# A change to a kernel

A Trainium2 kernel in Tile. Each change is traced through the code before it is run; then its result is given, and at the end why.

## The inputs

From the reference program:

~~~python
D_MODEL = 2048
BATCH = 1
SEQ = 256
DEPTH = 1
N_MIXERS = 2
N_A_LAYERS = (DEPTH + N_MIXERS - 1) // N_MIXERS
N_B_LAYERS = DEPTH // N_MIXERS
HGRN_EXPAND = 128
HGRN_HEADS = D_MODEL // HGRN_EXPAND
HGRN_KEY_DIM = HGRN_HEADS * HGRN_EXPAND
HGRN_HEAD_V = D_MODEL // HGRN_HEADS
CHUNK = 64
CONV_WIDTH = 3
FFN_DIM = 5632
EPS = 1e-6
kernel_name = "bidir_hgrn2_shortconv_convffn_hybrid"
_drawn_inputs = setup_inputs
def setup_inputs(seed: int = 0) -> dict:
    key = jax.random.key(seed)
    ks = jax.random.split(key, 16)
    D, K, F = D_MODEL, HGRN_KEY_DIM, FFN_DIM
    nrm = lambda k, shape, scale: jax.random.normal(k, shape, jnp.float32) * scale
    return {
        "x": nrm(ks[0], (BATCH, SEQ, D), 1.0),
        "hgrn_w_in": nrm(ks[1], (N_A_LAYERS, D, 3 * K + 2 * D), D ** -0.5),
        "hgrn_w_out": nrm(ks[2], (N_A_LAYERS, D, D), D ** -0.5),
        "hgrn_gnorm": 1.0 + nrm(ks[3], (N_A_LAYERS, HGRN_HEAD_V), 0.02),
        "hgrn_lower_bounds": nrm(ks[4], (2, N_A_LAYERS, K), 1.0),
        "sconv_w_in": nrm(ks[5], (N_B_LAYERS, D, 3 * D), D ** -0.5),
        "sconv_w_conv": nrm(ks[6], (N_B_LAYERS, CONV_WIDTH, D), CONV_WIDTH ** -0.5),
        "sconv_w_out": nrm(ks[7], (N_B_LAYERS, D, D), D ** -0.5),
        "ffn_w_in": nrm(ks[8], (DEPTH, D, 2 * F), D ** -0.5),
        "ffn_w_conv": nrm(ks[9], (DEPTH, CONV_WIDTH, 2 * F), CONV_WIDTH ** -0.5),
        "ffn_w_out": nrm(ks[10], (DEPTH, F, D), F ** -0.5),
        "norm_pre_mix": 1.0 + nrm(ks[11], (DEPTH, D), 0.02),
        "norm_post_mix": 1.0 + nrm(ks[12], (DEPTH, D), 0.02),
        "norm_pre_ffn": 1.0 + nrm(ks[13], (DEPTH, D), 0.02),
        "norm_post_ffn": 1.0 + nrm(ks[14], (DEPTH, D), 0.02),
    }
def setup_inputs(seed=0):
    import zlib
    import numpy as np
    out = dict(_drawn_inputs(seed))
    spreads = {}
    factors = {'hgrn_gnorm': 3.392, 'norm_post_mix': 3.532, 'norm_pre_ffn': 3.352, 'norm_post_ffn': 4.829}
    for name, (base, spread) in spreads.items():
        noise = np.random.default_rng([zlib.crc32(name.encode()), seed]).standard_normal(out[name].shape)
        drawn = base * np.exp(spread * noise) if base else spread * noise
        out[name] = __import__('jax').numpy.asarray(drawn.astype(out[name].dtype))
    for name, factor in factors.items():
        out[name] = (out[name] * factor).astype(out[name].dtype)
    return out
~~~

## The kernel

This version passes the check below.

~~~python
from collections import deque
from contextlib import ExitStack
import numpy as np
import concourse.bass as bass
import concourse.tile as tile
from concourse import mybir
from concourse._compat import with_exitstack
from concourse.masks import make_identity
F32 = mybir.dt.float32
F32R = mybir.dt.float32r
U8 = mybir.dt.uint8
AF = mybir.ActivationFunctionType
ALU = mybir.AluOpType
AX = mybir.AxisListType
P = 128
T = 256
D = 2048
KT = D // P
NH = 16
HG = 4
NG = NH // HG
FF = 5632
FT = FF // P
NJ = FF // 512
EPS = 1e-6
NLEV = 7
LOOK = 3
WARM = 18
ORDER = [(s, g) for g in range(NG - 1) for s in "qfbgv"][:-1]
ORDER += [("q", NG - 1), ("f", NG - 1), ("b", NG - 1), ("v", NG - 2), ("g", NG - 1), ("v", NG - 1)]
C_PRE = 0
C_PREF = C_PRE + KT
C_GN = C_PREF + KT
C_LB = C_GN + 1
C_CW = C_LB + 2 * NH
C_END = C_CW + 3 * 2 * FT
@with_exitstack
def encoder_layer(
    ctx: ExitStack,
    tc: tile.TileContext,
    x: bass.AP,
    w_in: bass.AP,
    w_o: bass.AP,
    w_up: bass.AP,
    w_dn: bass.AP,
    par: bass.AP,
    post: bass.AP,
    masks: bass.AP,
    out: bass.AP,
):
    nc = tc.nc
    V, S, G = nc.vector, nc.scalar, nc.gpsimd
    def pool(stack, name, bufs=1, **kw):
        return stack.enter_context(tc.tile_pool(name=name, bufs=bufs, **kw))
    const = pool(ctx, "const")
    small = pool(ctx, "small")
    wraw = pool(ctx, "wraw", 3)
    wspl = pool(ctx, "wspl", 4)
    astack = ExitStack()
    acts = pool(astack, "acts", side="right")
    ps_g = pool(ctx, "ps_g", 6, space=bass.MemoryType.PSUM)
    ps_t = pool(ctx, "ps_t", 2, space=bass.MemoryType.PSUM)
    def stile(n, name):
        return small.tile([P, n], F32, name=name, tag=name)
    prm = const.tile([P, C_END], F32, name="prm")
    ident = const.tile([P, P], F32, name="ident")
    mneg = const.tile([P, 2 * HG], F32, name="mneg")
    r1 = const.tile([P, T], F32, name="rt", tag="rt")
    x_v = x.rearrange("(m p) d -> p m d", p=P)
    out_v = out.rearrange("(m p) d -> p m d", p=P)
    chunks = []
    chunks += [(w_in, 4 * "qfbvg".index(s) + g, 4) for s, g in ORDER]
    chunks += [(w_o, n, 4) for n in range(4)]
    C_UP = len(chunks)
    chunks += [(w_up, c, 4) for j in range(NJ) for c in (j, NJ + j)]
    chunks += [(w_dn, n, NJ) for n in range(4)]
    subs = [(ci, s) for ci, (_, _, nkg) in enumerate(chunks) for s in range(2 * nkg)]
    raws, parts = {}, {}
    at = {"prep": 0, "use": 0, "chunk": 0, "load": 0}
    soon, later, extra = deque(), deque(), []
    def step():
        if soon or later:
            (soon or later).popleft()()
    def load(pieces=1):
        ci, s = subs[at["load"]]
        wd, c, _ = chunks[ci]
        raw = wraw.tile([P, 4, 512], F32, name="raw", tag="raw")
        src = wd[c, s // 2].rearrange("p (k n) -> p k n", n=512)
        w = 4 // pieces
        raws[ci, s // 2] = raw
        at["load"] += 2
        for i in range(pieces):
            nc.sync.dma_start(raw[:, w * i : w * i + w], src[:, w * i : w * i + w])
            yield
    def prep(upto):
        while at["prep"] < min(upto, len(subs)):
            i = at["prep"]
            if at["load"] <= i:
                list(load())
            ci, s = subs[i]
            src = raws[ci, s // 2][:, 2 * (s % 2) : 2 * (s % 2) + 2, :]
            pl, sfx = (extra[0], str(s)) if ci == C_UP - 1 and s >= 2 * chunks[ci][2] - 4 else (wspl, "")
            hi = pl.tile([P, 2, 512], F32R, name="whi", tag="whi" + sfx)
            lo = pl.tile([P, 2, 512], F32R, name="wlo", tag="wlo" + sfx)
            for j in [slice(0, 1), slice(1, 2)] if i == 0 else [slice(0, 2)]:
                S.copy(hi[:, j], src[:, j])
                V.tensor_tensor(lo[:, j], src[:, j], hi[:, j].bitcast(F32), op=ALU.subtract)
            parts[ci, s] = (hi, lo)
            at["prep"] += 1
    nop = lambda: None
    def flush():
        while soon or later:
            step()
    def gemm(xx, order="plain", need=None, pre=None, mid=None):
        ci = at["chunk"]
        at["chunk"] += 1
        nsub = 2 * chunks[ci][2]
        base = subs.index((ci, 0))
        both = lambda r: [(s, m) for s in r for m in range(2)]
        each = lambda r: [(s, m) for m in range(2) for s in r]
        if order == "plain":
            seq = both(range(nsub))
        elif order == "head":
            seq = each(range(4)) + both(range(4, nsub))
        else:
            seq = both(range(nsub - 4)) + each(range(nsub - 4, nsub))
        ps = [ps_g.tile([P, 512], F32, name="pg", tag="pg") for _ in range(2)]
        for s, m in seq:
            if s == need:
                flush()
            if pre and m == 0:
                pre(s)
            if order == "head" and s < 4:
                ahead = 4 + m * s
            elif order == "tail" and s >= nsub - 4 - LOOK:
                late = s - (nsub - 4)
                ahead = nsub + (min(0, 2 * late) if late < 0 else late + 1 if m == 0 else 4)
            else:
                ahead = s + (LOOK if ci else 1)
            prep(base + ahead)
            hi, lo = parts[ci, s]
            for j in range(2):
                k = 2 * s + j
                a, b = (xx[:, k, i, m * P : (m + 1) * P] for i in range(2))
                mm = nc.tensor.matmul(ps[m], a, hi[:, j, :], start=(k == 0), stop=False)
                if j == 0 and (order == "head" and s < 4 or order == "tail" and m == 1 and s >= nsub - 4):
                    tc.keep_in_program_order(mm)
                nc.tensor.matmul(ps[m], a, lo[:, j, :], start=False, stop=False)
                nc.tensor.matmul(ps[m], b, hi[:, j, :], start=False, stop=(k == 2 * nsub - 1))
            if m == 1 or order == "head" and s < 4:
                step()
            if mid and (s, m) == (nsub - 1, 0):
                mid(ps)
        return ps
    def gemm_t(xx, need=None, pre=None):
        ci = at["chunk"]
        at["chunk"] += 1
        nsub = 2 * chunks[ci][2]
        base = subs.index((ci, 0))
        ps = [ps_g.tile([P, 2, T], F32, name="pg", tag="pg") for _ in range(4)]
        for s in range(nsub):
            if s == need:
                flush()
            if pre:
                pre(s)
            prep(base + s + (LOOK if ci else 1))
            hi, lo = parts[ci, s]
            for n in range(4):
                cs = slice(n * P, (n + 1) * P)
                for j in range(2):
                    k = 2 * s + j
                    nc.tensor.matmul(ps[n], hi[:, j, cs], xx[:, k], start=(k == 0), stop=False)
                    last = k == 2 * nsub - 1
                    nc.tensor.matmul(ps[n][:, 0, :], lo[:, j, cs], xx[:, k, 0, :], start=False, stop=last)
            step()
        return ps
    def rsqrt_mean(dst, ss, n):
        V.tensor_scalar(dst, ss, 1.0 / n, EPS, op0=ALU.mult, op1=ALU.add)
        G.tensor_tensor(dst, dst, mneg[:, : dst.shape[1]], op=ALU.pow)
    def spread(rs, name):
        tp = ps_t.tile([P, 2, T], F32, name="tp", tag="tp")
        for m in range(2):
            a = rs[:, m : m + 1].broadcast_to([P, P])
            nc.tensor.matmul(tp[:, 0, m * P : (m + 1) * P], a, ident, start=True, stop=True)
        S.copy(name, tp[:, 0, :])
    def two_tiles(dst_fn, srcs, after=None):
        def one(i):
            tp = ps_t.tile([P, 2, T], F32, name="tp", tag="tp")
            for j in range(2):
                for m in range(2):
                    c0 = (2 * i + j) * P
                    nc.tensor.transpose(tp[:, j, m * P : (m + 1) * P], srcs[m][:, c0 : c0 + P], ident)
            dst_fn(i, tp)
            if i == 1 and after:
                after()
        soon.extend([lambda: one(0), lambda: one(1)])
    xx = acts.tile([P, KT, 2, T], F32R, name="xx", tag="xx")
    hstack = ExitStack()
    sstack = ExitStack()
    spool = pool(sstack, "start", side="right")
    xs = spool.tile([P, 2, D], F32, name="xs")
    def load_x(a, b):
        nc.sync.dma_start(xs[:, :, a:b], x_v[:, :, a:b])
    nc.sync.dma_start(prm[:, :C_CW], par[:, :C_CW])
    load_x(0, 256)
    first = load(4)
    next(first), next(first)
    load_x(256, 512)
    list(first)
    load_x(512, 1024)
    list(load(2))
    load_x(1024, 1536)
    load_x(1536, 2048)
    make_identity(nc, ident)
    G.memset(mneg, -0.5)
    def load_rest():
        nc.sync.dma_start(prm[:, C_CW:], par[:, C_CW:])
    warm = ps_t.tile([P, 2, T], F32, name="tp", tag="tp")
    for i in range(WARM):
        nc.tensor.transpose(warm[:, 0, :P], ident, ident)
    lbr = prm[:, C_LB : C_LB + 2 * NH].rearrange("p (n l) -> p n l", l=1)
    lmx, lex, lsm = (spool.tile([P, 2 * NH], F32, name=n) for n in ("lmx", "lex", "lsm"))
    lb, lb1 = stile(2 * NH, "lb"), stile(2 * NH, "lb1")
    V.tensor_reduce(lmx, lbr, axis=AX.X, op=ALU.max)
    V.tensor_tensor(lex, lbr.rearrange("p n l -> p (n l)"), lmx, op=ALU.subtract)
    S.activation(lex, lex, AF.Exp)
    V.tensor_reduce(lsm, lex.rearrange("p (n l) -> p n l", l=1), axis=AX.X, op=ALU.add)
    V.reciprocal(lsm, lsm)
    V.tensor_tensor(lex, lex, lsm, op=ALU.mult)
    V.tensor_tensor(lb, lex, lex, op=ALU.subtract)
    V.tensor_scalar(lb1, lb, -1.0, 1.0, op0=ALU.mult, op1=ALU.add)
    def split_x(k2):
        tp = ps_t.tile([P, 2, T], F32, name="tp", tag="tp")
        for j in range(2):
            k = 2 * k2 + j
            for m in range(2):
                nc.tensor.transpose(tp[:, j, m * P : (m + 1) * P], xs[:, m, k * P : (k + 1) * P], ident)
        for j in range(2):
            k = 2 * k2 + j
            w1 = prm[:, C_PRE + k : C_PRE + k + 1]
            S.activation(xx[:, k, 0, :], tp[:, j, :], AF.Copy, scale=w1)
        for j in range(2):
            k = 2 * k2 + j
            w1 = prm[:, C_PRE + k : C_PRE + k + 1]
            V.scalar_tensor_tensor(
                xx[:, k, 1, :], tp[:, j, :], w1, xx[:, k, 0, :].bitcast(F32), op0=ALU.mult, op1=ALU.subtract
            )
    ss1, rs1 = stile(8, "ss1"), stile(2, "rs1")
    def square_x(q):
        for m in range(2):
            jk = spool.tile([P, 512], F32, name="jk", tag="jk", bufs=2)
            i = 4 * m + q
            c = slice(q * 512, (q + 1) * 512)
            tc.keep_in_program_order(S.activation(jk, xs[:, m, c], AF.Square, accum_out=ss1[:, i : i + 1]))
    def mean_x():
        sx = stile(2, "sx")
        V.tensor_reduce(sx, ss1.rearrange("p (m q) -> p m q", q=4), axis=AX.X, op=ALU.add)
        rsqrt_mean(rs1, sx, D)
        soon.extend([nop, lambda: spread(rs1, r1)])
    split_x(0)
    split_x(1)
    ps0 = gemm_t(xx, pre=lambda s: split_x(s + 2) if 2 * s + 4 < KT else None)
    soon.extend([lambda q=q: square_x(q) for q in range(4)] + [mean_x])
    ps1 = gemm_t(xx)
    load_rest()
    sstack.close()
    opool = pool(hstack, "oacts", side="right")
    oo = opool.tile([P, KT, 2, T], F32R, name="oo")
    mk = opool.tile([P, NLEV - 1, P], U8, name="mk")
    nc.sync.dma_start(mk, masks.rearrange("p (l t) -> p l t", t=P))
    rstack = ExitStack()
    hp = pool(rstack, "hgrn")
    nat = pool(rstack, "nat", 2)
    nsub_h = 2 * HG
    def silu_nat(ps, m, dst):
        sg = nat.tile([P, 512], F32, name="sg", tag="sg")
        S.activation(sg, ps[m], AF.Sigmoid, scale=rs1[:, m : m + 1])
        V.scalar_tensor_tensor(dst, ps[m], rs1[:, m : m + 1], sg, op0=ALU.mult, op1=ALU.mult)
    st = {}
    def each_token(ps, dst, r):
        for i, p in enumerate(ps):
            z = dst[:, i, :]
            S.copy(z, p[:, 1, :])
            V.tensor_tensor(z, p[:, 0, :], z, op=ALU.add)
        V.tensor_tensor(dst, dst, r[:, None, :].broadcast_to([P, len(ps), T]), op=ALU.mult)
    def do_q(g):
        ps = gemm_t(xx) if g else ps0
        qT = hp.tile([P, HG, T], F32, name="qT", tag="qT")
        each_token(ps, qT, r1)
        sg = nat.tile([P, HG, T], F32, name="qn", tag="qn")
        S.activation(sg, qT, AF.Sigmoid)
        V.tensor_tensor(qT, qT, sg, op=ALU.mult)
        st["q", g] = qT
    def do_f(g, d):
        ps = gemm_t(xx) if g or d else ps1
        sn = nat.tile([P, HG, T], F32, name="qn", tag="qn")
        each_token(ps, sn, r1)
        S.activation(sn, sn, AF.Sigmoid)
        if d == 0:
            flush()
            st["f", g] = hp.tile([P, 2, HG, T], F32, name="f", tag="f")
            st["k", g] = hp.tile([P, 2, HG, T], F32, name="ks", tag="ks")
            st["d", g] = hp.tile([P, 2, HG, T], F32, name="qs", tag="qs")
        f, kk, qq = st["f", g][:, d], st["k", g][:, d], st["d", g][:, 1 - d]
        def put():
            for h in range(HG):
                c = d * NH + g * HG + h
                V.tensor_scalar(
                    f[:, h, :], sn[:, h, :], lb1[:, c : c + 1], lb[:, c : c + 1], op0=ALU.mult, op1=ALU.add
                )
        def rest():
            V.tensor_scalar(kk, f, -1.0, 1.0, op0=ALU.mult, op1=ALU.add)
            V.tensor_tensor(qq, st["q", g], f, op=ALU.mult)
        soon.extend([put, rest])
    def cut(t, off, dims):
        return bass.AP(t.tensor, t.offset + off, [list(t.ap[0])] + dims)
    def halves(t, m, c0=0, n=HG * T):
        return cut(t, c0, [[2 * m, n // (2 * m)], [HG * T + m, 2], [1, m]])
    def do_scores(g):
        q, ks, qs = st["q", g], st["k", g], st["d", g]
        Sd = hp.tile([P, nsub_h, P], F32, name="Sd", tag="Sd", bufs=2)
        So = [hp.tile([P, HG, P], F32, name="So", tag=f"So{d}", bufs=2) for d in range(2)]
        st["S", g] = (Sd, So)
        bp = [st["f", g]]
        kc = [None]
        def diag(i):
            if i == 0:
                kc[0] = hp.tile([P, HG, T], F32, name="kc", tag="kc")
                V.tensor_tensor(kc[0], ks[:, 0], ks[:, 1], op=ALU.add)
            sc = ps_t.tile([P, HG, P], F32, name="sc", tag="tp")
            for j in range(HG):
                h, b = (HG * i + j) // 2, (HG * i + j) % 2
                sl = slice(b * P, (b + 1) * P)
                nc.tensor.matmul(sc[:, j, :], kc[0][:, h, sl], q[:, h, sl], start=True, stop=True)
            V.tensor_tensor(
                Sd[:, HG * i : HG * i + HG, :], sc, ident[:, None, :].broadcast_to([P, HG, P]), op=ALU.mult
            )
            if i == 1:
                gather(1)
        def gather(m):
            kc[0] = hp.tile([P, HG, T], F32, name="kc", tag="kc")
            S.copy(kc[0].rearrange("p h (n two m) -> p (h n) two m", two=2, m=m), halves(ks, m))
        def level(lev):
            m = 1 << lev
            scs = []
            for i in range(2):
                sc = ps_t.tile([P, HG, P], F32, name="sc", tag="tp")
                for j in range(HG):
                    h, b = (HG * i + j) // 2, (HG * i + j) % 2
                    sl = slice(b * P, (b + 1) * P)
                    r = halves(qs, m, h * T + b * P, P)
                    nc.tensor.matmul(sc[:, j, :], kc[0][:, h, sl], r, start=True, stop=True)
                scs.append(sc)
            w = HG * T // m
            act = lambda t: cut(t, 0, [[HG * T + m, 2], [2 * m, w // 2], [1, m]])
            V.tensor_tensor(act(ks), act(ks), cut(bp[0], 1, [[w - 1, 2], [2, w // 2], [0, m]]), op=ALU.mult)
            if lev < NLEV - 1:
                gather(2 * m)
            V.tensor_tensor(act(qs), act(qs), cut(bp[0], w + 1, [[-(w + 1), 2], [2, w // 2], [0, m]]), op=ALU.mult)
            if lev < NLEV - 1:
                nbp = hp.tile([P, 2, w // 2], F32, name="bp", tag=f"bp{lev}")
                bv = cut(bp[0], 0, [[2, w], [1, 2]])
                V.tensor_tensor(nbp.rearrange("p d n -> p (d n)"), bv[:, :, 0], bv[:, :, 1], op=ALU.mult)
                bp[0] = nbp
            for i, sc in enumerate(scs):
                sd = Sd[:, HG * i : HG * i + HG, :]
                if lev == NLEV - 1:
                    S.copy(sd[:m, :, m:], sc[:m, :, m:])
                    S.copy(sd[m:, :, :m], sc[m:, :, :m])
                else:
                    V.copy_predicated(sd, mk[:, lev, None, :].broadcast_to([P, HG, P]), sc)
        def across(d):
            sc = ps_t.tile([P, HG, P], F32, name="sc", tag="tp")
            s0, t0 = d * P, (1 - d) * P
            for h in range(HG):
                nc.tensor.matmul(
                    sc[:, h, :], ks[:, d, h, s0 : s0 + P], qs[:, 1 - d, h, t0 : t0 + P], start=True, stop=True
                )
            S.copy(So[d], sc)
        later.extend([lambda: diag(0), lambda: diag(1)])
        later.extend([lambda lev=lev: level(lev) for lev in range(NLEV)])
        later.extend([lambda: across(0), lambda: across(1)])
    def do_g(g):
        ps = gemm(xx)
        sg = [nat.tile([P, 512], F32, name="gg", tag=f"gg{m}", bufs=1) for m in range(2)]
        for m in range(2):
            silu_nat(ps, m, sg[m])
        st["g", g] = sg
    def do_v(g):
        ps = gemm(xx)
        v = hp.tile([P, 2, 512], F32, name="v", tag="v")
        for m in range(2):
            S.activation(v[:, m, :], ps[m], AF.Copy, scale=rs1[:, m : m + 1])
        st["v", g] = v
    def do_o(g):
        (Sd, So), v, sg = st["S", g], st["v", g], st["g", g]
        og = []
        def one(b):
            o = ps_t.tile([P, HG, P], F32, name="sc", tag="tp")
            for h in range(HG):
                cs = slice(h * P, (h + 1) * P)
                nc.tensor.matmul(o[:, h, :], Sd[:, 2 * h + b, :], v[:, b, cs], start=True, stop=False)
                nc.tensor.matmul(o[:, h, :], So[1 - b][:, h, :], v[:, 1 - b, cs], start=False, stop=True)
            sso = small.tile([P, HG], F32, name="sso", tag="sso", bufs=2)
            sq = nat.tile([P, 512], F32, name="sg", tag="sg")
            for h in range(HG):
                S.activation(sq[:, h * P : (h + 1) * P], o[:, h, :], AF.Square, accum_out=sso[:, h : h + 1])
            ro = small.tile([P, HG], F32, name="ro", tag="ro", bufs=2)
            rsqrt_mean(ro, sso, P)
            t = nat.tile([P, 512], F32, name="og", tag="og")
            for h in range(HG):
                cs = slice(h * P, (h + 1) * P)
                V.scalar_tensor_tensor(t[:, cs], o[:, h, :], ro[:, h : h + 1], sg[b][:, cs], op0=ALU.mult, op1=ALU.mult)
            og.append(t)
        gn = prm[:, C_GN : C_GN + 1]
        def put(i, tp):
            sl = slice(g * HG + 2 * i, g * HG + 2 * i + 2)
            S.activation(oo[:, sl, 0, :], tp, AF.Copy, scale=gn)
            V.scalar_tensor_tensor(
                oo[:, sl, 1, :], tp, gn, oo[:, sl, 0, :].bitcast(F32), op0=ALU.mult, op1=ALU.subtract
            )
        soon.extend([lambda: one(0), lambda: one(1)])
        two_tiles(put, og)
    for part, g in ORDER:
        if part == "q":
            do_q(g)
        elif part == "f":
            do_f(g, 0)
        elif part == "b":
            do_f(g, 1)
            do_scores(g)
        elif part == "g":
            do_g(g)
        else:
            do_v(g)
            do_o(g)
    ps0 = gemm(oo, need=6)
    rstack.close()
    xpool = pool(ctx, "xpool")
    x2 = xpool.tile([P, 2, D], F32, name="x2")
    bstack = ExitStack()
    bpool = pool(bstack, "bpool", side="right")
    wp = bpool.tile([P, D], F32, name="wp")
    mw = bpool.tile([P, 2, D], F32, name="mw")
    nc.sync.dma_start(wp, post[0:1, :].broadcast_to([P, D]))
    nc.sync.dma_start(x2, x_v)
    def project(xx_, sfx, ps0, wp, mw, jp, done):
        ss = stile(8, "ss" + sfx)
        part = stile(2, "part" + sfx)
        rs = stile(2, "rs" + sfx)
        def take(n, m, ps):
            cs = slice(n * 512, (n + 1) * 512)
            jk = jp.tile([P, 512], F32, name="jk", tag="jk", bufs=2)
            i = 4 * m + n
            S.activation(jk, ps[m], AF.Square, accum_out=ss[:, i : i + 1])
            if n == 3:
                r = rs[:, m : m + 1]
                V.tensor_scalar(r, ss[:, i : i + 1], 1.0 / D, part[:, m : m + 1], op0=ALU.mult, op1=ALU.add)
                G.tensor_tensor(r, r, mneg[:, :1], op=ALU.pow)
            V.tensor_tensor(mw[:, m, cs], ps[m], wp[:, cs], op=ALU.mult)
            if n == 3:
                done(m, r)
        for n in range(4):
            if n < 3:
                ps = ps0 if n == 0 else gemm(xx_)
                take(n, 0, ps)
            else:
                V.tensor_reduce(part, ss.rearrange("p (m q) -> p m q", q=4)[:, :, :3], axis=AX.X, op=ALU.add)
                V.tensor_scalar(part, part, 1.0 / D, EPS, op0=ALU.mult, op1=ALU.add)
                ps = gemm(xx_, "tail", mid=lambda ps: take(3, 0, ps))
            take(n, 1, ps)
    hh = acts.tile([P, KT, 2, T], F32R, name="hh", tag="xx")
    ss2, sx2, rs2 = stile(8, "ss2"), stile(2, "sx2"), stile(2, "rs2")
    def mix_done(m, rs):
        ms = slice(m * P, (m + 1) * P)
        def add(n):
            cs = slice(n * 512, (n + 1) * 512)
            V.scalar_tensor_tensor(x2[:, m, cs], mw[:, m, cs], rs, x2[:, m, cs], op0=ALU.mult, op1=ALU.add)
        def split(n):
            if n < 3:
                add(n + 1)
            tp = ps_t.tile([P, 4, P], F32, name="tp", tag="tp")
            for j in range(4):
                nc.tensor.transpose(tp[:, j, :], x2[:, m, n * 512 + j * P : n * 512 + (j + 1) * P], ident)
            for j in range(4):
                k = 4 * n + j
                w1 = prm[:, C_PREF + k : C_PREF + k + 1]
                S.activation(hh[:, k, 0, ms], tp[:, j, :], AF.Copy, scale=w1)
            for j in range(4):
                k = 4 * n + j
                w1 = prm[:, C_PREF + k : C_PREF + k + 1]
                V.scalar_tensor_tensor(
                    hh[:, k, 1, ms], tp[:, j, :], w1, hh[:, k, 0, ms].bitcast(F32), op0=ALU.mult, op1=ALU.subtract
                )
        def square(n):
            jk = bpool.tile([P, 512], F32, name="jk", tag="jk", bufs=2)
            i = 4 * m + n
            c = slice(n * 512, (n + 1) * 512)
            tc.keep_in_program_order(S.activation(jk, x2[:, m, c], AF.Square, accum_out=ss2[:, i : i + 1]))
        sp[m] = [lambda n=n: split(n) for n in range(4)]
        sq[m] = [lambda n=n: square(n) for n in range(4)]
        add(0)
        if m == 0:
            soon.extend([nop] + sp[0][:2] + [nop])
        else:
            soon.extend([nop, sp[1][0], sp[1][1], sp[0][2], sp[1][2], sp[0][3], sp[1][3]])
            soon.extend([lambda n=n: (sq[0][n](), sq[1][n]()) for n in range(4)])
    sp, sq = {}, {}
    extra.append(bpool)
    project(oo, "m", ps0, wp, mw, bpool, mix_done)
    ps0 = gemm(hh, "head")
    flush()
    V.tensor_reduce(sx2, ss2.rearrange("p (m q) -> p m q", q=4), axis=AX.X, op=ALU.add)
    rsqrt_mean(rs2, sx2, D)
    r2 = const.tile([P, T], F32, name="rt", tag="rt")
    spread(rs2, r2)
    bstack.close()
    hstack.close()
    gpool = pool(ctx, "gpool")
    gg = gpool.tile([P, FT, 2, T], F32R, name="gg")
    cstack = ExitStack()
    cp = pool(cstack, "cp")
    fn = pool(cstack, "fn", 2)
    def up(c, done):
        ps = gemm_t(hh) if c else ps0
        acc = cp.tile([P, 4, T], F32, name="acc", tag="acc", bufs=2)
        def put(i, tp):
            for j in range(2):
                ct = 4 * c + 2 * i + j
                cw = [prm[:, C_CW + 3 * ct + r : C_CW + 3 * ct + r + 1] for r in range(3)]
                a, z = acc[:, 2 * i + j, :], tp[:, j, :]
                S.activation(a, z, AF.Copy, scale=cw[1])
            for j in range(2):
                ct = 4 * c + 2 * i + j
                cw = [prm[:, C_CW + 3 * ct + r : C_CW + 3 * ct + r + 1] for r in range(3)]
                a, z = acc[:, 2 * i + j, :], tp[:, j, :]
                V.scalar_tensor_tensor(a[:, 1:T], z[:, 0 : T - 1], cw[0], a[:, 1:T], op0=ALU.mult, op1=ALU.add)
                V.scalar_tensor_tensor(a[:, 0 : T - 1], z[:, 1:T], cw[2], a[:, 0 : T - 1], op0=ALU.mult, op1=ALU.add)
        if c == 0:
            un = [fn.tile([P, 512], F32, name="un", tag="un") for _ in range(2)]
            for m in range(2):
                S.activation(un[m], ps[m], AF.Copy, scale=rs2[:, m : m + 1])
            two_tiles(put, un, lambda: done(acc))
            return
        z = [fn.tile([P, 2, T], F32, name="un", tag="un") for _ in range(2)]
        for i in range(2):
            each_token(ps[2 * i : 2 * i + 2], z[i], r2)
        soon.extend([lambda: put(0, z[0]), lambda: put(1, z[1]), lambda: done(acc)])
    for j in range(NJ):
        gate = []
        def gate_done(a, gate=gate):
            S.activation(a, a, AF.Silu)
            gate.append(a)
        def val_done(a, gate=gate, j=j):
            sl = slice(4 * j, 4 * j + 4)
            V.tensor_tensor(a, gate[0], a, op=ALU.mult)
            S.copy(gg[:, sl, 0, :], a)
            V.tensor_tensor(gg[:, sl, 1, :], a, gg[:, sl, 0, :].bitcast(F32), op=ALU.subtract)
        up(j, gate_done)
        up(NJ + j, val_done)
    ps0 = gemm(gg, need=20)
    cstack.close()
    astack.close()
    dpool = pool(ctx, "dpool")
    wp2 = dpool.tile([P, D], F32, name="wp2")
    fw = dpool.tile([P, 2, D], F32, name="fw")
    nc.sync.dma_start(wp2, post[1:2, :].broadcast_to([P, D]))
    def ffn_done(m, rs):
        for n in range(4):
            cs = slice(n * 512, (n + 1) * 512)
            V.scalar_tensor_tensor(fw[:, m, cs], fw[:, m, cs], rs, x2[:, m, cs], op0=ALU.mult, op1=ALU.add)
            nc.sync.dma_start(out_v[:, m, cs], fw[:, m, cs])
    project(gg, "f", ps0, wp2, fw, dpool, ffn_done)
def _masks():
    s, t = np.arange(P)[:, None], np.arange(P)[None, :]
    m = [1 << lev for lev in range(NLEV - 1)]
    mk = np.stack([(s // (2 * i) == t // (2 * i)) & (s // i != t // i) for i in m], axis=1)
    return mk.astype(np.uint8).reshape(P, -1)
def _lay(inputs):
    f = lambda n: np.asarray(inputs[n])
    w_in, w_o = f("hgrn_w_in")[0], f("hgrn_w_out")[0]
    w_up, w_dn = f("ffn_w_in")[0], f("ffn_w_out")[0]
    def tiles(w):
        k, n = w.shape
        w = w.reshape(k // 512, 4, P, n // 512, 512).transpose(3, 0, 2, 1, 4)
        return np.ascontiguousarray(w).reshape(n // 512, k // 512, P, 4 * 512)
    cw = f("ffn_w_conv")[0].reshape(3, 2 * FT, P).transpose(2, 1, 0).reshape(P, -1)
    lbd = f("hgrn_lower_bounds")[:, 0].reshape(2, NH, P).transpose(2, 0, 1).reshape(P, -1)
    par = np.concatenate(
        [
            f("norm_pre_mix")[0].reshape(KT, P).T,
            f("norm_pre_ffn")[0].reshape(KT, P).T,
            f("hgrn_gnorm")[0][:, None],
            lbd,
            cw,
        ],
        axis=1,
    )
    post = np.concatenate([f("norm_post_mix"), f("norm_post_ffn")], axis=0)
    c = np.ascontiguousarray
    return {
        "x": c(f("x")[0]),
        "w_in": tiles(w_in),
        "w_o": tiles(w_o),
        "w_up": tiles(w_up),
        "w_dn": tiles(w_dn),
        "par": c(par),
        "post": c(post),
        "masks": _masks(),
    }
def kernel(**inputs):
    import concourse.bacc as bacc
    from concourse.bass_utils import run_bass_kernel_spmd
    nc = bacc.Bacc("TRN2", target_bir_lowering=False, num_devices=1)
    arrays, args = {}, []
    for name, a in _lay(inputs).items():
        arrays[f"in_{name}"] = a
        args.append(nc.dram_tensor(f"in_{name}", a.shape, mybir.dt.from_np(a.dtype), kind="ExternalInput").ap())
    args.append(nc.dram_tensor("out_0", (T, D), F32, kind="ExternalOutput").ap())
    with tile.TileContext(nc, schedule_with_timeline_sim=True) as tc:
        encoder_layer(tc, *args)
    r = run_bass_kernel_spmd(nc, [arrays], core_ids=[0])
    return r.results[0]["out_0"].reshape(1, T, D)
~~~

## The check

Each version is built for the chip and then run in the instruction-level simulator with its race detector on. The run must end, and the outputs must be finite and agree with the reference within bounds. A version can fail by a data race, a semaphore race, a deadlock, NaN or inf, wrong values, a read of memory that it has not written, or a refusal by the build. The simulator fills memory that was never written with NaN and refuses most reads of bytes that still belong to an earlier tile. Tile gives a tile its slot at its first write; tiles of one tag take their slots in the order in which the code first writes them, while other ready work may be reordered; a deadlock over slots is found when the kernel is built. The race detector takes semaphore waits and drains, with what follows from them, as order. Queue order serves between TensorE's matmuls and transposes, except in the row-tile case below; on another engine it does not order a compute instruction's write after an earlier compute instruction's read, whatever the distance. It also counts as data races, when nothing orders them, two engines on one PSUM bank and 32-partition quadrant, reads included; two matmuls from different row tiles of one tiling mode into one bank and quadrant; and two Pool instructions in which different Q7 cores both read or both write the same 16 partitions, the cores being counted from each operand's start partition. A wait on an engine's compute instruction covers its earlier compute instructions. Most reads of SBUF or PSUM bytes last written under another tensor's name are refused, padding included.

## Change 1, to the kernel above

~~~diff
--- before.py
+++ after.py
@@ -108,6 +108,10 @@
             parts[ci, s] = (hi, lo)
             at["prep"] += 1
     nop = lambda: None
+    def mm(out, a, b, **kw):
+        return tc.keep_in_program_order(nc.tensor.matmul(out, a, b, **kw))
+    def tr(out, a):
+        return tc.keep_in_program_order(nc.tensor.transpose(out, a, ident))
     def flush():
         while soon or later:
             step()
@@ -142,11 +146,9 @@
             for j in range(2):
                 k = 2 * s + j
                 a, b = (xx[:, k, i, m * P : (m + 1) * P] for i in range(2))
-                mm = nc.tensor.matmul(ps[m], a, hi[:, j, :], start=(k == 0), stop=False)
-                if j == 0 and (order == "head" and s < 4 or order == "tail" and m == 1 and s >= nsub - 4):
-                    tc.keep_in_program_order(mm)
-                nc.tensor.matmul(ps[m], a, lo[:, j, :], start=False, stop=False)
-                nc.tensor.matmul(ps[m], b, hi[:, j, :], start=False, stop=(k == 2 * nsub - 1))
+                mm(ps[m], a, hi[:, j, :], start=(k == 0), stop=False)
+                mm(ps[m], a, lo[:, j, :], start=False, stop=False)
+                mm(ps[m], b, hi[:, j, :], start=False, stop=(k == 2 * nsub - 1))
             if m == 1 or order == "head" and s < 4:
                 step()
             if mid and (s, m) == (nsub - 1, 0):
@@ -169,9 +171,9 @@
                 cs = slice(n * P, (n + 1) * P)
                 for j in range(2):
                     k = 2 * s + j
-                    nc.tensor.matmul(ps[n], hi[:, j, cs], xx[:, k], start=(k == 0), stop=False)
+                    mm(ps[n], hi[:, j, cs], xx[:, k], start=(k == 0), stop=False)
                     last = k == 2 * nsub - 1
-                    nc.tensor.matmul(ps[n][:, 0, :], lo[:, j, cs], xx[:, k, 0, :], start=False, stop=last)
+                    mm(ps[n][:, 0, :], lo[:, j, cs], xx[:, k, 0, :], start=False, stop=last)
             step()
         return ps
     def rsqrt_mean(dst, ss, n):
@@ -181,19 +183,19 @@
         tp = ps_t.tile([P, 2, T], F32, name="tp", tag="tp")
         for m in range(2):
             a = rs[:, m : m + 1].broadcast_to([P, P])
-            nc.tensor.matmul(tp[:, 0, m * P : (m + 1) * P], a, ident, start=True, stop=True)
+            mm(tp[:, 0, m * P : (m + 1) * P], a, ident, start=True, stop=True)
         S.copy(name, tp[:, 0, :])
-    def two_tiles(dst_fn, srcs, after=None):
+    def two_tiles(dst_fn, srcs, queue, after=None):
         def one(i):
             tp = ps_t.tile([P, 2, T], F32, name="tp", tag="tp")
             for j in range(2):
                 for m in range(2):
                     c0 = (2 * i + j) * P
-                    nc.tensor.transpose(tp[:, j, m * P : (m + 1) * P], srcs[m][:, c0 : c0 + P], ident)
+                    tr(tp[:, j, m * P : (m + 1) * P], srcs[m][:, c0 : c0 + P])
             dst_fn(i, tp)
             if i == 1 and after:
                 after()
-        soon.extend([lambda: one(0), lambda: one(1)])
+        queue.extend([lambda: one(0), lambda: one(1)])
     xx = acts.tile([P, KT, 2, T], F32R, name="xx", tag="xx")
     hstack = ExitStack()
     sstack = ExitStack()
@@ -217,7 +219,7 @@
         nc.sync.dma_start(prm[:, C_CW:], par[:, C_CW:])
     warm = ps_t.tile([P, 2, T], F32, name="tp", tag="tp")
     for i in range(WARM):
-        nc.tensor.transpose(warm[:, 0, :P], ident, ident)
+        tr(warm[:, 0, :P], ident)
     lbr = prm[:, C_LB : C_LB + 2 * NH].rearrange("p (n l) -> p n l", l=1)
     lmx, lex, lsm = (spool.tile([P, 2 * NH], F32, name=n) for n in ("lmx", "lex", "lsm"))
     lb, lb1 = stile(2 * NH, "lb"), stile(2 * NH, "lb1")
@@ -234,7 +236,7 @@
         for j in range(2):
             k = 2 * k2 + j
             for m in range(2):
-                nc.tensor.transpose(tp[:, j, m * P : (m + 1) * P], xs[:, m, k * P : (k + 1) * P], ident)
+                tr(tp[:, j, m * P : (m + 1) * P], xs[:, m, k * P : (k + 1) * P])
         for j in range(2):
             k = 2 * k2 + j
             w1 = prm[:, C_PRE + k : C_PRE + k + 1]
@@ -331,7 +333,7 @@
             for j in range(HG):
                 h, b = (HG * i + j) // 2, (HG * i + j) % 2
                 sl = slice(b * P, (b + 1) * P)
-                nc.tensor.matmul(sc[:, j, :], kc[0][:, h, sl], q[:, h, sl], start=True, stop=True)
+                mm(sc[:, j, :], kc[0][:, h, sl], q[:, h, sl], start=True, stop=True)
             V.tensor_tensor(
                 Sd[:, HG * i : HG * i + HG, :], sc, ident[:, None, :].broadcast_to([P, HG, P]), op=ALU.mult
             )
@@ -349,7 +351,7 @@
                     h, b = (HG * i + j) // 2, (HG * i + j) % 2
                     sl = slice(b * P, (b + 1) * P)
                     r = halves(qs, m, h * T + b * P, P)
-                    nc.tensor.matmul(sc[:, j, :], kc[0][:, h, sl], r, start=True, stop=True)
+                    mm(sc[:, j, :], kc[0][:, h, sl], r, start=True, stop=True)
                 scs.append(sc)
             w = HG * T // m
             act = lambda t: cut(t, 0, [[HG * T + m, 2], [2 * m, w // 2], [1, m]])
@@ -373,13 +375,14 @@
             sc = ps_t.tile([P, HG, P], F32, name="sc", tag="tp")
             s0, t0 = d * P, (1 - d) * P
             for h in range(HG):
-                nc.tensor.matmul(
+                mm(
                     sc[:, h, :], ks[:, d, h, s0 : s0 + P], qs[:, 1 - d, h, t0 : t0 + P], start=True, stop=True
                 )
             S.copy(So[d], sc)
-        later.extend([lambda: diag(0), lambda: diag(1)])
-        later.extend([lambda lev=lev: level(lev) for lev in range(NLEV)])
-        later.extend([lambda: across(0), lambda: across(1)])
+        later.extend([nop, lambda: (diag(0), diag(1))])
+        for lev in range(NLEV):
+            later.extend([nop, lambda lev=lev: level(lev)])
+        later.extend([nop, lambda: (across(0), across(1))])
     def do_g(g):
         ps = gemm(xx)
         sg = [nat.tile([P, 512], F32, name="gg", tag=f"gg{m}", bufs=1) for m in range(2)]
@@ -399,8 +402,8 @@
             o = ps_t.tile([P, HG, P], F32, name="sc", tag="tp")
             for h in range(HG):
                 cs = slice(h * P, (h + 1) * P)
-                nc.tensor.matmul(o[:, h, :], Sd[:, 2 * h + b, :], v[:, b, cs], start=True, stop=False)
-                nc.tensor.matmul(o[:, h, :], So[1 - b][:, h, :], v[:, 1 - b, cs], start=False, stop=True)
+                mm(o[:, h, :], Sd[:, 2 * h + b, :], v[:, b, cs], start=True, stop=False)
+                mm(o[:, h, :], So[1 - b][:, h, :], v[:, 1 - b, cs], start=False, stop=True)
             sso = small.tile([P, HG], F32, name="sso", tag="sso", bufs=2)
             sq = nat.tile([P, 512], F32, name="sg", tag="sg")
             for h in range(HG):
@@ -419,8 +422,9 @@
             V.scalar_tensor_tensor(
                 oo[:, sl, 1, :], tp, gn, oo[:, sl, 0, :].bitcast(F32), op0=ALU.mult, op1=ALU.subtract
             )
-        soon.extend([lambda: one(0), lambda: one(1)])
-        two_tiles(put, og)
+        queue = soon if g == NG - 2 else later
+        queue.extend([nop, lambda: one(0), lambda: one(1), nop])
+        two_tiles(put, og, queue)
     for part, g in ORDER:
         if part == "q":
             do_q(g)
@@ -481,7 +485,7 @@
                 add(n + 1)
             tp = ps_t.tile([P, 4, P], F32, name="tp", tag="tp")
             for j in range(4):
-                nc.tensor.transpose(tp[:, j, :], x2[:, m, n * 512 + j * P : n * 512 + (j + 1) * P], ident)
+                tr(tp[:, j, :], x2[:, m, n * 512 + j * P : n * 512 + (j + 1) * P])
             for j in range(4):
                 k = 4 * n + j
                 w1 = prm[:, C_PREF + k : C_PREF + k + 1]
@@ -540,7 +544,7 @@
             un = [fn.tile([P, 512], F32, name="un", tag="un") for _ in range(2)]
             for m in range(2):
                 S.activation(un[m], ps[m], AF.Copy, scale=rs2[:, m : m + 1])
-            two_tiles(put, un, lambda: done(acc))
+            two_tiles(put, un, soon, lambda: done(acc))
             return
         z = [fn.tile([P, 2, T], F32, name="un", tag="un") for _ in range(2)]
         for i in range(2):
~~~

### Trace

**Step 1. Hunks in order.**
- Adds `mm` and `tr`, wrappers that pass each TensorE matmul or transpose to `tc.keep_in_program_order`.
- `gemm`: all three matmuls per k use `mm`. The local name `mm` and its condition are gone. Touches tag `pg`.
- `gemm_t` and `spread` use `mm` (tags `pg`, `tp`).
- `two_tiles` uses `tr` and takes a `queue` argument ahead of `after`.
- The warm-up, `split_x`, `diag`, `level`, `across`, `do_o` and `split` use the wrappers, with the same operands.
- `do_scores`: `later` goes from 11 entries to 2 + 14 + 2 = 18. The two `diag` calls share one entry, as do the two `across` calls.
- `do_o`: 6 entries `[nop, one0, one1, nop, t0, t1]` go to `soon` for g = 2, else to `later`.
- `up(0)` passes `soon` to `two_tiles`.

**Step 2. Names and arguments.** `gemm` no longer assigns `mm`, so the closure name resolves to the outer function. `tr` reads `ident`, made before either wrapper is called. No later line in `encoder_layer` assigns `mm` or `tr`. Both callers of `two_tiles` match the new signature: `two_tiles(put, og, queue)` and `two_tiles(put, un, soon, lambda: done(acc))`. The body of `keep_in_program_order` is not printed; the old code already gave it a matmul and an activation. That a transpose returns the same kind of object is not shown, but both are builders on `nc.tensor`.

**Step 3. Can TensorE program order make a cycle over `pg`?** The tag has 6 slots. `ps0 = gemm_t(...)` takes 4 and `ps1 = gemm_t(xx)` takes 4, before `do_q(0)` reads `ps0`. So ps1's tile n=2 at s=0 waits for a slot of ps0, and all TensorE work coded later now stands behind it, including `spread(rs1, r1)`, which runs at the seventh step of that `gemm_t` (four squares, `mean_x`, nop, spread). Does releasing ps0 need r1? `each_token` first runs `S.copy(z, p[:, 1, :])` and `V.tensor_tensor(z, p[:, 0, :], z, op=ALU.add)`. The multiply by `r` comes afterwards and reads only `dst`. The reads that free ps0 therefore need only the ps0 matmuls and the first use of `qT`.

**Step 4. Does `qT` wait on something behind the stalled TensorE?** It is the first tile of its tag in `hp`, a left-side pool. Left before `hp`: wraw 3×8 KiB, wspl 2 tags×4×4 KiB = 32 KiB, and about 3 KiB of const plus small. `hp` is about 60 KiB and `nat` 20 KiB, reaching roughly 140 KiB. On the right, `acts` holds 32 KiB and the `start` pool about 21 KiB, so they begin near 155 KiB of 208. No overlap with old `start` bytes delays `qT`. Tile sizes are unchanged by the diff.

**Step 5. ACT and DVE in that stall.** Weight slots fill too: ps1's sub 4 would need sub 0's slot, held until n=2 and n=3 run. The hi copy for sub 4 is an unmarked `S.copy`, and the `do_q` copies are unmarked, so ready ones may overtake it. The marked activations of `square_x` read `xs` and write `jk`; that part is unchanged. No TensorE instruction coded after the stalled one is needed to free ps0, so no cycle closes through the new order.

**Step 6. Other slot waits under fixed TensorE order.** A cycle needs a use (read or write) of an old tile coded after the write that reuses its slot, or in that same instruction.
- `tp`, 2 slots: `level` takes two and its copies end inside the same call. `diag`, `across`, `one`, `split` and `put` read before the next is written. The warm tile has no reader, and its transposes are all coded before the next `tp` tile.
- Weight slots, plain order: at s, subs up to s+2 are ready; sub s+2 reuses the slot of s-2, whose matmuls are coded earlier.
- Order "head": at m=0 four subs are prepared. At (1, m=1) `ahead` is 5, so sub 4 takes sub 0's slot after (0, m=1).
- Order "tail": at s = nsub-4 and m=0, `ahead` = nsub+1, one sub of the next chunk; the last four subs sit in `bpool`. The slot reused is that of nsub-8, finished.
- `pg` elsewhere: each product is evacuated before a third pair or a second set of four is written.

**Step 7. Queue count for g = 0.** After `b`: `soon` holds put and rest, `later` 18, total 20. `do_g` and `do_v` give 8 steps each, leaving 4: nop, level 6, nop, across. `do_o(0)` now appends 6 to `later`, behind across, so S[0] is complete before `one(0)`. Had these stayed in `soon`, `one` would have run before `across`; `queue = soon if g == NG - 2 else later` avoids that. `do_q(1)` runs 8 of the 10; `do_f(1, 0)` runs t0 and t1 and then flushes. g = 1 counts the same way.

**Step 8. Are tiles overwritten before those delayed reads?** `v` and `gg` of group 0 are read by `one` in the gemm of `do_q(1)`, and are rewritten only in `do_g(1)` and `do_v(1)`. `qT` of group 1 is coded after `diag` of group 0, already gone at step 4 of 20. `f`, `ks` and `qs` are first rewritten after the flush. The two `og` slots are read by t0 and t1 before the next group's.

**Step 9. g = 2 and g = 3.** The flush in f3 finishes scores(2). After b3, 20 entries. v2 runs put, rest, nop, diag, nop, L0, nop, L1, leaving 12. `do_o(2)` puts 6 in `soon`, which precede scores(3); S[2], v2 and gg2 all exist. g3's gemm runs those 6, then nop and L2; only afterwards does `do_g(3)` rewrite `gg`. Sd and So have two slots, so S[3] does not replace S[2]. v3's gemm runs nop/L3 to nop/L6, 8 entries. Left: nop, across. Then `do_v(3)` writes `v`, whose group 2 readers are already coded.

**Step 10. Last group into the output projection.** `do_o(3)` adds 6 to `later`, total 8. `gemm(oo, need=6)` steps once per s for s=0..5: nop, across, nop, one0, one1, nop. At (6, 0) `flush()` codes t0 and t1, writing `oo` k=12..15, before any matmul of s=6 (k=12, 13). For s ≤ 5, k ≤ 11, groups 0 to 2, all written. `rstack.close()` comes after. No unwritten read.

**Step 11. Races and values.** Operands, start flags and engines are unchanged. Two matmuls per `o[:, h, :]` stay a closed pair before the next head starts. TensorE stays in queue order, with full 128-row operands. Cross-engine dependencies on moved reads are still traced from the tiles. Combining the two `across` calls makes the second tile's matmuls follow the first's, with distinct `So` tags.

**Step 12. Forecast.** The riskiest new constraint is fixed TensorE order across the eight `pg` tiles of ps0 and ps1 in six slots; `V.tensor_tensor(z, p[:, 0, :], z, op=ALU.add)`, which frees ps0 without r1, closes it. The riskiest moved read is `So` in `one`, closed by appending to the same `later` queue. What remains is the unprinted behaviour of the ordering helper. A pass is expected.

Verdict before the run: it passes the check (chance of passing: 89 in 100).

### Result

The version passed the check. It also gave the right result on a Trainium2 chip.

## Why change 1 passed

A near version deadlocked:

~~~text
DeadlockException: Deadlock detected!
Tile gg_4231 (needed by I-4235, InstTensorScalarPtr from kernel.py::280) is waiting for a slot of tag 'gg0' of pool 'nat' (bufs=1); all of that tag's slots are held by gg_3151.
Tile gg_4232 (needed by I-4238, InstTensorScalarPtr from kernel.py::280) is waiting for a slot of tag 'gg1' of pool 'nat' (bufs=1); all of that tag's slots are held by gg_3152.
Tile sg_4381 (needed by I-4382, InstActivation from kernel.py::410) is waiting for a slot of tag 'sg' (without tag= or offset=, a tile's tag is its name) of pool 'nat' (bufs=2); all of that tag's slots are held by sg_4233, sg_4236.
[cut]
~~~

From that version to this one:

~~~diff
--- before.py
+++ after.py
@@ -423,6 +423,7 @@
                 oo[:, sl, 1, :], tp, gn, oo[:, sl, 0, :].bitcast(F32), op0=ALU.mult, op1=ALU.subtract
             )
-        later.extend([nop, lambda: one(0), lambda: one(1), nop])
-        two_tiles(put, og, later)
+        queue = soon if g == NG - 2 else later
+        queue.extend([nop, lambda: one(0), lambda: one(1), nop])
+        two_tiles(put, og, queue)
     for part, g in ORDER:
         if part == "q":
~~~

The place most easily broken is group 2. Its `do_v` comes after `do_f(3, 1)`, so `do_o(2)` is queued with 12 entries of the group 3 scores still in `later`. The line that keeps it right is `queue = soon if g == NG - 2 else later`. `step()` empties `soon` first, so the eight steps of the `do_g(3)` product run nop, one(0), one(1), nop and the two transpose entries, then nop and level 2. Only then does `silu_nat` write the `gg0` and `gg1` tiles, one buffer each.

In the near version the six entries stood behind those 12. The eight steps reached only level 5, so the readers of group 2's `gg` tiles were coded after the new writes. The message fits. gg_4231 and gg_4232 wait for gg_3151 and gg_3152, likely group 2's. sg_4381, likely `sq` in `one`, waits for sg_4233 and sg_4236, likely the sigmoid tiles that I-4235 and I-4238 must still read. Those instructions wait for `gg`, so the cycle closes. The rule comes from the message and the check's text: a slot is freed only when its readers are done, and tiles of one tag are written in code order.

The trace in hindsight. The forecast was right. Step 9 decided it: "only afterwards does `do_g(3)` rewrite `gg`". Its counts (12 left, six in `soon`, then nop and L2) hold on recount.

Step 9 is false in "The flush in f3 finishes scores(2)". Of 20 entries, g2 runs 8, q3 runs 8, and the steps of f3's product run the last 4; the flush finds nothing.

Step 6 is false for one product in "the last four subs sit in `bpool`". That holds for `w_o`. The last `w_dn` product keeps them in `wspl`, where subs 18 to 21 reuse the slots of 14 to 17, already used.

Step 12 ranks `So` as the riskiest moved read; the near run shows it was `gg`. The result settles the doubt about the unprinted ordering helper and the `pg` stall.

To carry over. When deferred work moves between queues, count for each group which entries run before the next write of every single-buffered tag they read, especially for a group whose order differs from the others.
